# Gate projection pass by seven block products: schedule of the operand splits against the eviction tiles

A Trainium2 kernel in Tile, reviewed for correctness before it was run.

## The reference

~~~python
import jax, jax.numpy as jnp
from jax import lax
import numpy as np
D_MODEL = 1024
BATCH = 1
SEQ = 1024
DEPTH = 1
PLE_DIM = 256
HEAD_DIM = 64
FOX_HEADS = 8
SB_HEADS = 8
FOX_WIDTH = FOX_HEADS * HEAD_DIM
SB_WIDTH = SB_HEADS * HEAD_DIM
D_FF = 2816
Q_BLOCK = 128
EPS = 1e-6
FORGET_BIAS_INIT = 2.0
IN_SIZES = (FOX_WIDTH, FOX_WIDTH, FOX_WIDTH, FOX_HEADS, SB_WIDTH, SB_WIDTH, SB_WIDTH, D_MODEL, D_MODEL)
IN_WIDTH = 3 * FOX_WIDTH + FOX_HEADS + 3 * SB_WIDTH + 2 * D_MODEL
kernel_name = "hybrid_fox_stickbreak_macaron_ple"
def rms_norm(x, g):
    xf = x.astype(jnp.float32)
    y = xf * lax.rsqrt(jnp.mean(xf * xf, axis=-1, keepdims=True) + EPS)
    return (y * g.astype(jnp.float32)).astype(x.dtype)
def swiglu(h, w_gate, w_up, w_down):
    return (jax.nn.silu(h @ w_gate) * (h @ w_up)) @ w_down
def to_blocks(t):
    b, s = t.shape[0], t.shape[1]
    return jnp.moveaxis(t.reshape(b, s // Q_BLOCK, Q_BLOCK, *t.shape[2:]), 1, 0)
def from_blocks(t):
    nb, b = t.shape[0], t.shape[1]
    return jnp.moveaxis(t, 0, 1).reshape(b, nb * Q_BLOCK, -1)
def forgetting_attention(q, k, v, log_f):
    s_len = q.shape[1]
    scale = HEAD_DIM ** -0.5
    F = jnp.cumsum(log_f, axis=1)
    Fk = jnp.transpose(F, (0, 2, 1))[:, :, None, :]
    kpos = jnp.arange(s_len)
    qpos = kpos.reshape(s_len // Q_BLOCK, Q_BLOCK)
    def one_block(args):
        qi, Fi, pi = args
        logits = jnp.einsum('bqhd,bkhd->bhqk', qi, k).astype(jnp.float32) * scale
        logits = logits + jnp.transpose(Fi, (0, 2, 1))[..., None] - Fk
        mask = pi[:, None] >= kpos[None, :]
        logits = jnp.where(mask, logits, -jnp.inf)
        w = jax.nn.softmax(logits, axis=-1)
        return jnp.einsum('bhqk,bkhd->bqhd', w.astype(v.dtype), v)
    out = lax.map(one_block, (to_blocks(q), to_blocks(F), qpos))
    return from_blocks(out)
def stick_breaking_attention(q, k, v):
    s_len = q.shape[1]
    scale = HEAD_DIM ** -0.5
    kpos = jnp.arange(s_len)
    qpos = kpos.reshape(s_len // Q_BLOCK, Q_BLOCK)
    def one_block(args):
        qi, pi = args
        z = jnp.einsum('bqhd,bkhd->bhqk', qi, k).astype(jnp.float32) * scale
        mask = kpos[None, :] < pi[:, None]
        log_beta = jax.nn.log_sigmoid(z)
        log_1m = jnp.where(mask, jax.nn.log_sigmoid(-z), 0.0)
        after = lax.cumsum(log_1m, axis=3, reverse=True) - log_1m
        a = jnp.where(mask, jnp.exp(log_beta + after), 0.0)
        return jnp.einsum('bhqk,bkhd->bqhd', a.astype(v.dtype), v)
    out = lax.map(one_block, (to_blocks(q), qpos))
    return from_blocks(out)
def split_columns(t):
    outs, start = [], 0
    for size in IN_SIZES:
        outs.append(t[..., start:start + size])
        start += size
    return outs
def setup_inputs(seed: int = 0) -> dict:
    key = jax.random.key(seed)
    ks = jax.random.split(key, 24)
    def w(k, shape, fan_in):
        return jax.random.normal(k, shape, jnp.float32) * (fan_in ** -0.5)
    def gain(k, shape):
        return 1.0 + 0.05 * jax.random.normal(k, shape, jnp.float32)
    L = DEPTH
    return {
        "x": jax.random.normal(ks[0], (BATCH, SEQ, D_MODEL), jnp.float32),
        "p": jax.random.normal(ks[1], (DEPTH, BATCH, SEQ, PLE_DIM), jnp.float32),
        "ffn1_norm": gain(ks[2], (L, D_MODEL)),
        "ffn1_w_gate": w(ks[3], (L, D_MODEL, D_FF), D_MODEL),
        "ffn1_w_up": w(ks[4], (L, D_MODEL, D_FF), D_MODEL),
        "ffn1_w_down": w(ks[5], (L, D_FF, D_MODEL), D_FF),
        "mix_norm": gain(ks[6], (L, D_MODEL)),
        "w_in": w(ks[7], (L, D_MODEL, IN_WIDTH), D_MODEL),
        "forget_bias": FORGET_BIAS_INIT + 0.1 * jax.random.normal(ks[8], (L, FOX_HEADS), jnp.float32),
        "q_norm": gain(ks[9], (L, HEAD_DIM)),
        "k_norm": gain(ks[10], (L, HEAD_DIM)),
        "w_branch_fox": w(ks[11], (L, FOX_WIDTH, D_MODEL), FOX_WIDTH),
        "w_branch_sb": w(ks[12], (L, SB_WIDTH, D_MODEL), SB_WIDTH),
        "w_out": w(ks[13], (L, D_MODEL, D_MODEL), D_MODEL),
        "ffn2_norm": gain(ks[14], (L, D_MODEL)),
        "ffn2_w_gate": w(ks[15], (L, D_MODEL, D_FF), D_MODEL),
        "ffn2_w_up": w(ks[16], (L, D_MODEL, D_FF), D_MODEL),
        "ffn2_w_down": w(ks[17], (L, D_FF, D_MODEL), D_FF),
        "ple_norm": gain(ks[18], (L, D_MODEL)),
        "w_ple_gate": w(ks[19], (L, D_MODEL, D_MODEL), D_MODEL),
        "w_ple_proj": w(ks[20], (L, PLE_DIM, D_MODEL), PLE_DIM),
    }
def reference(x, p, ffn1_norm, ffn1_w_gate, ffn1_w_up, ffn1_w_down, mix_norm, w_in,
              forget_bias, q_norm, k_norm, w_branch_fox, w_branch_sb, w_out,
              ffn2_norm, ffn2_w_gate, ffn2_w_up, ffn2_w_down, ple_norm,
              w_ple_gate, w_ple_proj):
    b, s_len, _ = x.shape
    for i in range(DEPTH):
        x = x + 0.5 * swiglu(rms_norm(x, ffn1_norm[i]), ffn1_w_gate[i], ffn1_w_up[i], ffn1_w_down[i])
        h = rms_norm(x, mix_norm[i])
        fq, fk, fv, f_logit, sq, sk, sv, g_fox, g_sb = split_columns(h @ w_in[i])
        fq = rms_norm(fq.reshape(b, s_len, FOX_HEADS, HEAD_DIM), q_norm[i])
        fk = rms_norm(fk.reshape(b, s_len, FOX_HEADS, HEAD_DIM), k_norm[i])
        fv = fv.reshape(b, s_len, FOX_HEADS, HEAD_DIM)
        log_f = jax.nn.log_sigmoid((f_logit + forget_bias[i]).astype(jnp.float32))
        y_fox = forgetting_attention(fq, fk, fv, log_f)
        sq = sq.reshape(b, s_len, SB_HEADS, HEAD_DIM)
        sk = sk.reshape(b, s_len, SB_HEADS, HEAD_DIM)
        sv = sv.reshape(b, s_len, SB_HEADS, HEAD_DIM)
        y_sb = stick_breaking_attention(sq, sk, sv)
        merged = (jax.nn.sigmoid(g_fox) * (y_fox @ w_branch_fox[i])
                  + jax.nn.sigmoid(g_sb) * (y_sb @ w_branch_sb[i]))
        x = x + merged @ w_out[i]
        x = x + 0.5 * swiglu(rms_norm(x, ffn2_norm[i]), ffn2_w_gate[i], ffn2_w_up[i], ffn2_w_down[i])
        x = x + jax.nn.sigmoid(rms_norm(x, ple_norm[i]) @ w_ple_gate[i]) * (p[i] @ w_ple_proj[i])
    return x
_drawn_inputs = setup_inputs
def setup_inputs(seed=0):
    import zlib
    import numpy as np
    out = dict(_drawn_inputs(seed))
    spreads = {}
    factors = {'ffn1_norm': 2.688,
     'forget_bias': 33.536,
     'q_norm': 7.221,
     'k_norm': 7.121,
     'ffn2_norm': 3.37,
     'ple_norm': 56.208}
    for name, (base, spread) in spreads.items():
        noise = np.random.default_rng([zlib.crc32(name.encode()), seed]).standard_normal(out[name].shape)
        drawn = base * np.exp(spread * noise) if base else spread * noise
        out[name] = __import__('jax').numpy.asarray(drawn.astype(out[name].dtype))
    for name, factor in factors.items():
        out[name] = (out[name] * factor).astype(out[name].dtype)
    return out
~~~

## The kernel before

This version deadlocked:

~~~text
DeadlockException: Deadlock detected!
Tile PT_673_5529 (needed by I-5531, InstTensorCopy from kernel.py::1028) is waiting for a slot of tag 'PT' of pool 'sb' (bufs=3); all of that tag's slots are held by PT_617_4990, PT_618_5009, PT_668_5495.
If the tiles on a line above must be live at the same time, raise bufs= for their tag or give some of them another tag.
  line 1632, in kernel: with _tile.TileContext(nc) as tc:
~~~

Parts that the change does not touch are left out, as marked.

~~~python
from contextlib import ExitStack
from itertools import chain as seq, islice
import types
import concourse.bass as bass
import concourse.tile as tile
from concourse import mybir
from concourse._compat import with_exitstack
from concourse.masks import make_identity
F32 = mybir.dt.float32
F32R = mybir.dt.float32r
BF16 = mybir.dt.bfloat16
AF = mybir.ActivationFunctionType
ALU = mybir.AluOpType
AX = mybir.AxisListType
NOSYNC = mybir.DependencyInfo(mybir.DependencyClass.NoSync, mybir.DependencyReason.DATA)
P = 128
S = 1024
D = 1024
FF = 2816
KD = D // P
NT = S // P
NF = FF // 256
HD = 64
NH = 8
EPS = 1e-6
BIG = 1e30
NG = 6
PSUM = {"sc": 3, "pt": 2, "av": 1, "pf": 2}
BUFS = {"X": 2, "H": 4, "RAW": 2, "WH": 3, "WL": 3, "T": 4, "GF": 3, "RN": 3,
        "Q": 2, "KH": 2, "KL": 2, "Y": 2, "PT": 3, "G": 1}
SIZE = {"X": 4096, "H": 4096, "RAW": 1088, "WH": 1088, "WL": 1088, "T": 1024, "GF": 1024, "RN": 1024,
        "Q": 1024, "KH": 1024, "KL": 1024, "Y": 1088, "PT": 1024, "G": 1024}
FQ, FK, FV, FL, SQ, SK, SV, GFOX, GSB = 0, 512, 1024, 1536, 1544, 2056, 2568, 3080, 4104
# ... lines 34 to 40 left out
):
    nc = tc.nc
    cp = ctx.enter_context(tc.tile_pool(name="const", bufs=1))
    st = ctx.enter_context(tc.tile_pool(name="stats", bufs=4))
    sb = ctx.enter_context(tc.tile_pool(name="sb", bufs=2))
    pp = ctx.enter_context(tc.tile_pool(name="pp", bufs=2, space=bass.MemoryType.PSUM))
    dp = ctx.enter_context(tc.tile_pool(name="dram", bufs=1, space=bass.MemoryType.DRAM))
# ... lines 48 to 51 left out
    def slot(tag, shape, dt=F32):
# ... lines 53 to 55 left out
        t = sb.tile([P, SIZE[tag]], dt, tag=tag, bufs=BUFS[tag], name=nm(tag))[0:shape[0], 0:n]
# ... lines 57 to 60 left out
    def stat(shape, tag, bufs=4):
        return st.tile(shape, F32, tag=tag, bufs=bufs, name=nm(tag))
    ring = [0, 0]
    def bank(tag):
        return pp.tile([P, 512], F32, tag=tag, bufs=PSUM[tag], name=nm("ps"))
# ... lines 66 to 75 left out
    def order(key, ins):
        prev = last.get(key)
        if prev is not None and not manual[0]:
            tc.add_manual_dep(ins.ins, prev.ins.name, NOSYNC, reason="order")
# ... lines 80 to 128 left out
    identf = cp.tile([P, P], F32, name="identf")
    make_identity(nc, identf[:])
    mask_fox = cp.tile([P, P], F32, name="mask_fox")
    nc.gpsimd.memset(mask_fox[:], 0.0)
    nc.gpsimd.affine_select(mask_fox[:], mask_fox[:], [[-1, P]], ALU.is_ge, -BIG, base=0, channel_multiplier=1)
    mask_sb = cp.tile([P, P], F32, name="mask_sb")
    nc.gpsimd.memset(mask_sb[:], 0.0)
    nc.gpsimd.affine_select(mask_sb[:], mask_sb[:], [[-1, P]], ALU.is_ge, 1.0, base=-1, channel_multiplier=1)
    mhalf = cp.tile([P, 16], F32, name="mhalf")
    nc.vector.memset(mhalf[:], -0.5)
    gains = cp.tile([P, 4, KD], F32, name="gains")
    xd = dp.tile([2, P, KD, 512], F32, name="x_mid")
    pd = dp.tile([KD, P, S], F32, name="p_proj")
    yd = dp.tile([8, P, S], F32, name="y_pairs")
    gd = dp.tile([16, P, S], F32, name="gates")
    fd = dp.tile([NH, S], F32, name="forget_sums")
    ad = [dp.tile([NF, P, 7, 512], F32, name=f"hidden_{i}") for i in range(2)]
# ... lines 146 to 149 left out
    def combo_begin(X, i, own):
        N = {"x": X, "g": gains[:, i, :], "h": {}}
# ... lines 152 to 227 left out
    PR = ((0, 0, (0, 0)), (1, 1, (0, 0)), (4, 2, (0, 1)), (3, 3, (1, 1)), (6, 4, (0, 1)), (5, 5, (1, 1)), (2, 6, (1, 0)))
# ... lines 229 to 237 left out
    def make_down(wdown, hid, chunks, scale, sum_tags):
        D_ = {}
        OP = {}
        A_ = {}
# ... lines 242 to 326 left out
    def ffn(N, wg, wu, wd, next_gain, resid, hid, tags, entry, tail):
        wsrc = [kp(w[0]) for w in (wg, wu)]
        wdown = wd[0].rearrange("(j k p) n -> k p j n", k=2, p=P)
        LA = 4
# ... lines 331 to 337 left out
        B = {}
# ... lines 339 to 450 left out
        C = {}
# ... lines 452 to 543 left out
        with tc.manual_schedule():
# ... lines 545 to 570 left out
            X = [slot("X", [P, KD, 512]) for _ in range(2)]
# ... lines 572 to 620 left out
    ALT = (("T", "GF"), ("T", "RN"))
    win = w_in[0]
    hT = []
    lfs = cp.tile([P, NT, NH], F32, name="log_f")
    NAT = (("WH", "WL"), ("WH", "WL"))
# ... lines 626 to 688 left out
    def fox_qk_units(pair, cell, col=None, vcell=None, sq_tag="PT"):
# ... lines 690 to 693 left out
        def unit(t):
# ... lines 695 to 704 left out
            N = cell["n"][half]
# ... lines 706 to 719 left out
    def fill_stacks(stacks, ps, cs, gain=None):
        Q, KH, KL = stacks
# ... lines 722 to 734 left out
    def fox_stack_units(cell, hh, out_cell, tag="pf"):
        def unit(half):
# ... lines 737 to 739 left out
            N = cell["n"][half]
# ... lines 741 to 818 left out
    def scores(step, fill, later=None):
        step["pr"] = []
        Q, KH, KL = step["st"]["st"]
        fox = step["fox"]
        for i in (2 * step["c"], 2 * step["c"] + 1):
# ... lines 824 to 826 left out
            T = slot("T", [P, S])
# ... lines 828 to 833 left out
            else:
                G = slot("GF", [P, S])
                R = slot("RN", [P, S])
# ... lines 837 to 874 left out
    def apply(step, fill, later=()):
# ... lines 876 to 908 left out
                mm = [mm[0], mm[2], mm[3], mm[1]]
            for i, (o, lh, r) in enumerate(mm):
                pe(nc.tensor.matmul(o, lh, r, start=(kpair == c and i == 0), stop=(kpair == 0 and i == 3)))
        def turn_and_scan(kpair):
            transposes(kpair)
            if later and kpair == c:
                later.pop(0)()
            fill()
        turn_and_scan(c)
        for kpair in range(c - 1, -1, -1):
            turn_and_scan(kpair)
            values(kpair + 1)
        for part in later:
            part()
        fill()
        values(0)
        Y = step["y"]
        hh = step["head"] % 2
        ys = Y["t"][hh * HD:(hh + 1) * HD, c * 256:(c + 1) * 256]
        nc.scalar.copy(ys, av[HD:P, :256])
        nc.vector.tensor_add(ys, av[0:HD, :256], ys)
        if hh == 1 and c == 3 and step["last"] is False:
            nc.sync.dma_start(yd[Y["idx"]], Y["t"][:])
    FOX_PAIRS = [2, 3, 0, 1]
    mx = {}
    def store_x(X, half):
        for j in range(4):
            nc.sync.dma_start(xd[half][:, 2 * j:2 * j + 2, :], X[half][:, 2 * j:2 * j + 2, :])
    def second_half(N, at, bank1, bank2, tags_):
        first, start, gap = at
        side = {first: [lambda: totals(N, bank1())], start - gap: [lambda: repeat(N)], start: [lambda: spread(N, bank2())]}
        for j in range(4):
            side.setdefault(start + gap * j, []).append(lambda j=j: scaled(N, j, tags_[j]))
            side.setdefault(start + gap * (j + 1), []).append(lambda j=j: high(N, j))
            side.setdefault(start + gap * (j + 2), []).append(lambda j=j: low(N, j))
        return side
    def mix_start():
        mx["v"], mx["qk"] = {}, {}
        mx["u1"] = v_units(FV + 256, NH, mx["v"])
        tags = (("T", "GF"), ("T", "Y"))
        mx["u2"], _ = fox_qk_units(FOX_PAIRS[0], mx["qk"], sq_tag="G")
        q0 = FOX_PAIRS[0] * P
        pieces = [[kp(win)[:, 4 * kh:4 * kh + 4, a:a + n] for a, n in cols] for cols in (((FV + 256, 256 + NH),), ((FQ + q0, P), (FK + q0, P))) for kh in range(2)]
        raws = {}
        def load_v(X):
            raws["v"] = [wraw_load(pieces[kh], 4, 256 + NH, "Y") for kh in range(2)]
        def split_v(X):
            mx["v"]["w"] = [wsplit(raws["v"][kh], 4, 256 + NH, NAT[kh]) for kh in range(2)]
        def load_qk(X):
            raws["qk"] = [wraw_load(pieces[2 + kh], 4, 256) for kh in range(2)]
        def end(X, N):
            hT.extend(halves(N))
            store_x(X, 1)
            for cell in loads[:1]:
                cell[1] = None
            side = second_half(N[1], (38, 80, 15), lambda: bank("pt"), lambda: bank("pt"), ("PT", "PT", "KH", "KH"))
            side[48] = [lambda: mx["qk"].update(w=[wsplit(raws["qk"][kh], 4, 256, tags[kh]) for kh in range(2)])]
            weave(seq(*[g for _, g in mx["u1"][:4] + mx["u2"][:4]]), side)
            gate_pass(N)
        return {3: [load_v], 4: [split_v], 5: [lambda X: store_x(X, 0)], 6: [load_qk], "h": ("Q", "Q", "PT", "KL"), "end": end}
    def gate_pass(N):
        last_n = NG - 1
        seqn = [(0, 1), (0, 2), (1, 1), (1, 2), (0, 5), (1, 5), (0, 6), (1, 6), (0, 7), (1, 7), (0, 3), (0, 4), (1, 3), (1, 4), (2, 1), (2, 2), (2, 6), (2, 5), (2, 7)]
        for n in range(3, last_n):
            seqn += [(n, 1), (n - 1, 4), (n, 2), (n - 1, 3), (n, 6), (n, 5), (n, 7)]
        n = last_n
        seqn += [(n, 1), (n - 1, 4), (n, 6), (n, 5), (n, 7), (n, 4), (n - 1, 3), (n, 2), (n, 3)]
        src = kp(win)
        W, hls, E, B, C, banks = {}, {}, {}, {}, {}, {}
        turn_ = [0]
        def load(n):
            c0 = GFOX + n * 256
            W[n] = {"r": [slot(("KL", "RAW")[n % 2], [P, 4, 256]) for _ in range(2)], "left": 7}
            for kh in range(2):
                nc.sync.dma_start(W[n]["r"][kh][:], src[:, 4 * kh:4 * kh + 4, c0:c0 + 256])
        def part(n, m):
            r = W[n]["r"]
            one, two = slice(0, P), slice(P, 256)
            if m in (6, 7):
                return W[n]["s"][:, 7 - m]
            return {1: r[0][:, :, one], 5: r[0][:, :, two], 2: r[1][:, :, one], 3: r[1][:, :, one], 4: r[1][:, :, two]}[m]
        def sums(n):
            W[n]["s"] = slot("Y", [P, 2, 4, P])
            a11, a21, a22, s3, s2 = part(n, 1), part(n, 5), part(n, 4), part(n, 7), part(n, 6)
            nc.gpsimd.tensor_sub(s3, a11, a21)
            nc.gpsimd.tensor_add(a21, a21, a22)
            nc.gpsimd.tensor_sub(s2, a21, a11)
        def prep(n, m):
            tag = ("WL", "WL", "WL", "WH", "WH", "WH")[turn_[0] % 6]
            turn_[0] += 1
            hl = hls[n, m] = slot(tag, [P, 2, 4, P], F32R)
            split(hl[:, 0], hl[:, 1], part(n, m), nc.scalar, nc.vector)
            if m == 1:
                sums(n)
            if m == 2:
                nc.gpsimd.tensor_sub(part(n, 2), part(n, 2), part(n, 6))
            W[n]["left"] -= 1
            if W[n]["left"] == 0 and n + 2 < NG:
                load(n + 2)
        def right(m, b, k):
            if m in (1, 2, 3):
                return hT[m // 3][b][:, 4 * (m > 1) + k, :]
            t = B[m]
            return t[b + k // 2 * 2][:, k % 2, :] if isinstance(t, list) else t[:, b, k, :]
        def product(n, m):
            key = (n, {1: "b", 6: "b", 7: "b", 4: "b", 2: "a", 5: "d", 3: "d"}[m])
            if m in (1, 2, 5):
                banks[key] = bank({"b": "sc", "a": "pt", "d": "pf"}[key[1]])
            ps, hl, i = banks[key], hls.pop((n, m)), 0
            for a, b in ((0, 0), (1, 0), (0, 1)):
                for k in range(4):
                    pe(nc.tensor.matmul(ps[:], hl[:, a, k, :], right(m, b, k), start=(m in (1, 2, 5) and i == 0), stop=(m in (4, 2, 3) and i == 11), skip_group_check=True))
                    i += 1
            return ps
        def evict(n, m, ps):
            if m == 1:
                E[n] = [slot(t, [P, 2, 512]) for t in (("PT", "G"), ("PT", "PT"))[n % 2]]
            e1, e2 = E[n]
            if m == 1:
                nc.scalar.copy(e1[:, 0, :], ps[:])
            elif m == 6:
                nc.scalar.copy(e1[:, 1, :], ps[:])
            elif m == 7:
                nc.scalar.copy(e2[:, 1, :], ps[:])
                nc.vector.tensor_add(e2[:, 1, :], e2[:, 1, :], banks[n, "d"][:])
                nc.scalar.activation(e2[:, 1, :], e2[:, 1, :], AF.Sigmoid)
            elif m == 4:
                nc.scalar.activation(e2[:, 0, :], ps[:], AF.Sigmoid)
                nc.sync.dma_start(gd[2 * n + 1].rearrange("p (h n) -> p h n", h=2), e2[:])
            else:
                c = 0 if m == 2 else 1
                nc.vector.tensor_add(e1[:, c, :], e1[:, c, :], ps[:])
                nc.scalar.activation(e1[:, c, :], e1[:, c, :], AF.Sigmoid)
                W[n]["e1"] = W[n].get("e1", 0) + 1
                if W[n]["e1"] == 2:
                    nc.sync.dma_start(gd[2 * n].rearrange("p (h n) -> p h n", h=2), e1[:])
        def home(m):
            if m == 5:
                B[m] = slot("X", [P, 2, 4, 512], F32R)
            else:
                B[m] = [slot(t, [P, 2, 512], F32R) for t in {6: ("T", "T", "T", "T"), 7: ("GF", "GF", "RN", "GF"), 4: ("Q", "Q", "KH", "KH")}[m]]
        def pair(m, b, i):
            t = B[m]
            return t[2 * i + b][:] if isinstance(t, list) else t[:, b, 2 * i:2 * i + 2, :]
        def wa(i):
            return N[1]["h"][i]
        def wb(i):
            return N[1]["h"][2 + i]
        def t1(i):
            if i == 0:
                home(5)
            c = C[i] = N[0]["h"][i]
            nc.vector.tensor_sub(c[:], wa(i)[:], c[:])
            nc.scalar.copy(pair(5, 0, i), c[:])
        def l1(i):
            nc.vector.tensor_sub(pair(5, 1, i), C[i][:], f(pair(5, 0, i)))
        def t23(i):
            nc.vector.tensor_sub(wa(i)[:], wb(i)[:], wa(i)[:])
            nc.vector.tensor_sub(wb(i)[:], wb(i)[:], C[i][:])
        def s(i, m, w):
            if m not in B:
                home(m)
            split(pair(m, 0, i), pair(m, 1, i), w(i)[:], nc.scalar, nc.vector)
        def t4(i):
            hi, lo = (hT[0][b][:, 4 + 2 * i:6 + 2 * i, :] for b in range(2))
            nc.vector.tensor_sub(wa(i)[:], f(hi), wb(i)[:])
            nc.vector.tensor_add(wa(i)[:], wa(i)[:], f(lo))
        units = [g for _, g in mx["u1"][4:] + mx["u2"][4:]]
        load(0)
        prep(0, 1)
        t1(0)
        t1(1)
        run(units[0])
        load(1)
        l1(0)
        l1(1)
        run(units[1])
        prep(0, 2)
        t23(0)
        t23(1)
        run(units[2])
        prep(1, 1)
        s(0, 6, wb)
        run(units[3])
        mx["sums"] = forget_logs(slot("WH", [P, 6, NT * NH]))
        s(0, 7, wa)
        run(units[4])
        prep(1, 2)
        t4(0)
        run(units[5])
        run(units[6])
        prep(0, 5)
        run(units[7])
        s(1, 6, wb)
        s(1, 7, wa)
        t4(1)
        LA = 4
        done = {(0, 1), (0, 2), (1, 1), (1, 2), (0, 5)}
        for q, (n, m) in enumerate(seqn):
            evict(n, m, product(n, m))
            if q == 2:
                s(0, 4, wa)
                s(1, 4, wa)
            for x in seqn[q:q + LA + 1]:
                if x not in done:
                    done.add(x)
                    prep(*x)
            if q == 12:
                forget_sums(mx["sums"])
    def attention():
        fox_pairs = FOX_PAIRS
        vf1, vf0, vs0, vs1 = mx["v"], {}, {}, {}
        qk = [mx["qk"]] + [{} for _ in range(3)]
        stacks = [{} for _ in range(16)]
        def fst(h, tag="pt"):
            return fox_stack_units(qk[h // 2], h % 2, stacks[h], tag)
        def sst(h):
            return sb_stack_units(h - 8, stacks[h])
        def run_all(units):
            for _, g in units:
                run(g)
        def mix(u, v):
            k = len(v) // len(u)
            r = []
            for i, a in enumerate(u):
                r.append(a)
                r += v[i * k:(i + 1) * k if i < len(u) - 1 else len(v)]
            return r
        OWN = ("G", "GF")
        c1, c1w = fox_qk_units(fox_pairs[1], qk[1], FV, vf0)
        ga, gaw = g_units(2 * NG, OWN)
        uq, uqw = fox_qk_units(fox_pairs[2], qk[2])
        gb, gbw = g_units(2 * NG + 1, OWN)
        c2, c2w = fox_qk_units(fox_pairs[3], qk[3], SV, vs0)
        gc, gcw = g_units(2 * NG + 2, OWN)
        fetch(c1w[0], c1w[1])
        place(c1w[0], c1w[1])
        fetch(c1w[2])
        place(c1w[2])
        fetch(c1w[3])
        place(c1w[3])
        fs = fst(0)
        run_all([fs[0], c1[0], fs[1], c1[1]])
        c1[5] = at(c1[5], (fetch, [gaw]))
        c1[6] = at(c1[6], (place, [gaw]))
        ga[0] = at(ga[0], (fetch, uqw))
        ga[1] = at(ga[1], (place, uqw))
        uq[3] = at(uq[3], (fetch, [gbw]))
        uq[5] = at(uq[5], (place, [gbw]), (fetch, c2w[:1]))
        uq[7] = at(uq[7], (place, c2w[:1]))
        gb[0] = at(gb[0], (fetch, c2w[1:3]))
        gb[1] = at(gb[1], (place, c2w[1:3]), (fetch, c2w[3:]))
        c2[0] = at(c2[0], (place, c2w[3:]))
        c2[5] = at(c2[5], (fetch, [gcw]))
        c2[6] = at(c2[6], (place, [gcw]))
        u8 = sst(8)
        gc[1] = at(gc[1], (weights, (stacks[8], 1)))
        fill = [c1[2:5], c1[5:], ga + uq[:2], uq[2:], gb + c2[:3], c2[3:], gc, u8]
        u9, uv = sst(9), v_units(SV + 256, 0, vs1)
        fill.append(u9 + uv[:2])
        fill.append(sst(10) + uv[2:4])
        fill.append(sst(11) + uv[4:6])
        fill.append(uv[6:] + sst(12))
        u, gs_ = sst(13), [g_units(m) for m in range(2 * NG + 3, 2 * KD)]
        gs_ = [x for g in gs_ for x in g]
        n = (len(gs_) + 2) // 3
        fill.append(u + gs_[:n])
        fill.append(sst(14) + gs_[n:2 * n])
        fill.append(sst(15) + gs_[2 * n:])
        fox_branch = fox_branch_units()
        fill.append(fox_branch[:8])
        TURNS = {}
        for x in range(1, 8):
            for half in range(2):
                key = (x, 0, 4) if half and x in (2, 4, 6) else (x - 1, 3 if x in (2, 4, 6) else 2 + half, 0)
                TURNS[key] = (x, half)
        fbs = [{} for _ in range(8)]
        def load_fb(h):
            if h < 8:
                head = fox_pairs[h // 2] * 2 + h % 2
                fbs[h]["t"] = slot("GF", [P, S])
                nc.sync.dma_start(fbs[h]["t"][:], fd[head].partition_broadcast(P))
        load_fb(0)
        ys = {}
        prev = None
        for h in range(16):
            fox = h < 8
            if h % 2 == 0:
                idx = fox_pairs[h // 2] if fox else 4 + (h - 8) // 2
                ys[h // 2] = {"t": slot("Y", [P, S]), "idx": idx}
            head = ys[h // 2]["idx"] % 4 * 2 + h % 2
            v = (vf1, vf0, vs0, vs1)[h // 4]
            load_fb(h + 1)
            total = sum(u[0] for u in fill[h])
            state = [0.0 if h else 1.0, 0.0]
            gens = [u[1] for u in fill[h]]
            def take(last=False):
                state[0] += total / 22
                while gens and (last or state[1] < state[0]):
                    cost = next(gens[0], None)
                    if cost is None:
                        gens.pop(0)
                    else:
                        state[1] += cost
            for c in range(4):
                y0, y1 = Y_AT.get((h, c), ((), ()))
                split_y(*y0)
                load_y(*y1)
                step = {"fox": fox, "c": c, "head": head, "st": stacks[h], "v": v, "y": ys[h // 2], "last": h == 15}
                if fox:
                    step["fb"] = fbs[h]
                later = []
                calls = [0]
                def take_and_turn():
                    take()
                    if (h, c, calls[0]) in TURNS:
                        x, half = TURNS[h, c, calls[0]]
                        run(fst(x, "sc" if calls[0] else "av")[half][1])
                    calls[0] += 1
                scores(step, take_and_turn, later if prev is not None else None)
                if prev is not None:
                    apply(prev, take_and_turn, later)
                prev = step
            take(True)
        rest = seq(*[g for _, g in fox_branch[8:]])
        apply(prev, lambda: run(islice(rest, 10)))
        run(rest)
        yt = ys[7]["t"]
        for half in range(2):
            cs = slice(half * 512, half * 512 + 512)
            split(yT[1][0][:, 3, cs], yT[1][1][:, 3, cs], yt[:, cs], nc.scalar, nc.vector)
    yT = []
    A = []
    Y_AT = {(14, 0): ((), range(4)), (14, 3): ((0, 1), ()), (15, 0): ((2, 3), (4, 5, 6)), (15, 1): ((4, 5), ()), (15, 2): ((6,), ())}
    Y_ = {}
    def load_y(*ks):
        for k in ks:
            if k == 0:
                Y_["t"] = slot("X", [P, 4, S])
            nc.sync.dma_start(Y_["t"][:, k % 4, :], yd[k])
    def split_y(*ks):
        for k in ks:
            g, i = divmod(k, 4)
            if i == 0:
                yT.append((slot("H", [P, 4, S], F32R), slot("H", [P, 4, S], F32R)))
            hi, lo = yT[g]
            split(hi[:, i, :], lo[:, i, :], Y_["t"][:, i, :], nc.scalar, nc.vector, True)
    def branch_steps(ps, g, m, half, w):
        i = 0
        for k in range(4):
            for a, b in ((0, 0), (0, 1), (1, 0)):
                pe(nc.tensor.matmul(ps[:], w[a][:, k, :], yT[g][b][:, k, half * 512:half * 512 + 512], start=(i == 0), stop=(i == 11)))
                i += 1
                yield 0.216
    def gated(dst, ps, gate, m, half):
        nc.sync.dma_start(dst, gd[gate * KD + m, :, half * 512:half * 512 + 512])
        nc.vector.tensor_mul(dst, dst, ps[:])
    def fox_branch_units():
        cells = [{} for _ in range(6)]
        for m in range(6):
            add_load(cells[m], lambda m=m: wload([kp(w_branch_fox[0])[:, :, m * P:(m + 1) * P]], 4, P))
        def unit(m, half):
            if half == 0:
                A.append(slot(("Q", "KH", "KL", "Y", "GF", "RN")[m], [P, S]))
            a = A[m]
            ps = bank("pf")
            yield from branch_steps(ps, 0, m, half, weights(cells[m]))
            gated(a[:, half * 512:half * 512 + 512], ps, 0, m, half)
        return [(12 * 0.216, unit(m, half)) for m in range(6) for half in range(2)]
    X = [slot("X", [P, KD, 512]) for _ in range(2)]
    N = []
    def first_entry(F):
        def load_x(half):
            for j in (0, 2, 1, 3) if half else range(4):
                nc.sync.dma_start(X[half][:, 2 * j:2 * j + 2, :], x[half][:, 2 * j:2 * j + 2, :])
        raw = {"p": [slot("T", [P, S]) for _ in range(2)], "w": [slot("Q", [P, D]) for _ in range(2)]}
        src = {"p": kp(p), "w": kp(w_ple_proj[0])}
        op = {"p": slot("H", [P, 2, 2, S], F32R), "w": slot("H", [P, 2, 2, D], F32R)}
        outs = {}
        def load_p(a, k):
            nc.sync.dma_start(raw[a][k][:], src[a][:, k, :])
        def split_p(a, k, h, eng_lo):
            cs = slice(h * 512, h * 512 + 512)
            split(op[a][:, 0, k, cs], op[a][:, 1, k, cs], raw[a][k][:, cs], nc.scalar, eng_lo)
        def project(units, ring):
            banks = [ring() for _ in units]
            i = 0
            for k in range(2):
                for a, b in ((0, 0), (1, 0), (0, 1)):
                    for ps, (m, h) in zip(banks, units):
                        pe(nc.tensor.matmul(ps[:], op["w"][:, b, k, m * P:(m + 1) * P], op["p"][:, a, k, h * 512:h * 512 + 512], start=(i == 0), stop=(i == 5)))
                    i += 1
            for ps, (m, h) in zip(banks, units):
                if m not in outs:
                    outs[m] = slot(("T", "T", "RAW", "RAW", "Y", "Y", "T", "T")[m], [P, S])
                if (m + h) % 2:
                    nc.vector.tensor_copy(outs[m][:, h * 512:h * 512 + 512], ps[:])
                else:
                    nc.scalar.copy(outs[m][:, h * 512:h * 512 + 512], ps[:])
        def store_p(*ms):
            for m in ms:
# ... lines 1310 to 1434 left out
    X, N = ffn(N, ffn1_w_gate, ffn1_w_up, ffn1_w_down, 1, x, ad[0], tags, first_entry, mix_start())
    gain_load(nc.sync, 2, ffn2_norm)
    gain_load(nc.sync, 3, ple_norm)
    gqk = cp.tile([P, 1], F32, name="gqk")
# ... lines 1439 to 1442 left out
    od = dp.tile([4, P, 7, 512], F32, name="branch_sums")
    xm = dp.tile([2, P, KD, 512], F32, name="x_mix")
# ... lines 1445 to 1485 left out
    N = []
    NORM_TAGS = (("PT", "WL", "WL", "WL"), ("GF", "RN", "PT", "PT"), ("GF", "RN", "WH", "PT"))
# ... lines 1488 to 1549 left out
    PLE_W = (NAT + ALT, (("WH", "WL"), ("T", "GF"), ("T", "RN"), ("PT", "PT")))
# ... lines 1551 to 1605 left out
_INS = ["x", "x_tokens", "p", "ffn1_norm", "ffn1_w_gate", "ffn1_w_up", "ffn1_w_down", "mix_norm", "w_in",
        "forget_bias", "q_norm", "k_norm", "w_branch_fox", "w_branch_sb", "w_out", "ffn2_norm",
        "ffn2_w_gate", "ffn2_w_up", "ffn2_w_down", "ple_norm", "w_ple_gate", "w_ple_proj"]
_OUTS = [((2, 128, 8, 512), "float32")]
def kernel(**inputs):
# ... lines 1611 to 1617 left out
    for name in _INS:
# ... lines 1619 to 1627 left out
        args.append(nc.dram_tensor(f"in_{name}_dram", a.shape, _mybir.dt.from_np(a.dtype), kind="ExternalInput").ap())
    for i, (shape, dtype) in enumerate(_OUTS):
        dt = _mybir.dt.from_np(_np.dtype(dtype))
        args.append(nc.dram_tensor(f"out_{i}_dram", shape, dt, kind="ExternalOutput").ap())
# ... lines 1632 to 1637 left out
~~~

## The change

The gate pass computes blocks of the sigmoid gates with seven block products per weight block instead of eight, accumulating partial results in PSUM and collecting four quadrants in two SBUF tiles per block. The change makes the hi/lo split of the fourth right-hand operand, held in the two `wa` tiles, happen one product earlier. The two `PT` slots under `wa` are then free before the second block's eviction tiles ask for them. The `PT` buffer count and the product order stay as they are.

~~~diff
--- before.py
+++ after.py
@@ -1105,9 +1105,9 @@
         LA = 4
         done = {(0, 1), (0, 2), (1, 1), (1, 2), (0, 5)}
         for q, (n, m) in enumerate(seqn):
             evict(n, m, product(n, m))
-            if q == 2:
+            if q == 1:
                 s(0, 4, wa)
                 s(1, 4, wa)
             for x in seqn[q:q + LA + 1]:
                 if x not in done:
~~~

## The check

The check is the build for the chip, then a run in the instruction-level simulator with its race detector on. The run must end, and the outputs must be finite and agree with the reference within bounds. The ways it can end:

A. it passes
B. a data race: two accesses to the same memory (SBUF, PSUM or DRAM) that nothing orders, a PSUM bank conflict among them
C. a semaphore race: a wait that different increments can meet, or an increment or clear that is not ordered with a wait and can change what the wait sees
D. deadlock or hang: instructions wait on each other for ever, whether the build finds the cycle, the simulator stops, or the run times out
E. NaN or inf turns up in an output or on the way
F. wrong values: finite, but they differ from the reference by more than the check allows
G. a read of memory that was never written or still holds another tile's data, or an access out of bounds
H. the build refuses the kernel: no space, an operand or instruction that the hardware rules do not allow, or a check of the builder such as low-precision accumulation
I. the chip stops the program with an error

## The review, before the run

**Slots of `PT` (the reported deadlock).** `second_half(..., ("PT", "PT", "KH", "KH"))` puts `wa(0)` and `wa(1)` in two of the three slots. `E[0][0]` takes the third at q=0.
- The old order wrote `E[1][0]` at q=2, in `evict(1, 1)`, before `s(0, 4, wa)` and `s(1, 4, wa)` had read `wa`.
- Now both splits follow `evict(0, 2)` at q=1, so `evict(1, 1)` finds a free slot. `E[1][1]`, first written at (1,7), q=9, takes the other.
- `E[2][0]` at q=14 follows the last use of `E[0][0]` at (0,3), q=10. `E[3]` at q=19 and q=25 follows (1,3) and (1,4) at q=12 and q=13. `E[4]` and `E[5]` repeat this pattern. The cycle is gone.

**Slots the moved code needs.** `home(4)` takes `Q,Q,KH,KH`. The old `Q` tiles are `C[0..1]`, last read in `t23(1)`. The old `KH` tiles are `wb`, last read in `t4(1)`. Both come before the loop, so this is safe.

**`WH`/`WL`.** The `forget_logs` slot appears to hold one `WH` until q=12, leaving two.
- `prep(1, 5)` at q=1 waits for product (1,2).
- `prep(0, 4)` at q=7 waits for product (1,7) at q=9. That product needs `evict(1, 6)`, which ScalarE runs earlier. There is no cycle.
- The `WL` slots come free in turn: 6, 7 and 8 are released before 12, 13 and 14.

**`G`, `Y`, `KL`/`RAW`.** `E[0][1]` leaves `G` at q=11 and `E[2][1]` enters at q=18. `load(2)` and `load(3)` follow the seventh `prep` of blocks 0 and 1. These are safe.

**PSUM.** Three `sc`, two `pt`, one `av` and two `pf` make eight banks. Bank "b" collects P1, P6, P7, P4, and bank "d" collects P5 then P3. `start` is set only on the first matmul for m = 1, 2, 5, each in its own bank, as the Trainium skill's PSUM page requires. Mid-group reads are ordered by Tile.

**Operand algebra.** T1 = B12−B11, T3 = B22−B12, T2 = B22−T1, and `t4` gives B21−T2. `s(i, 7, wa)` reads T3 before `t4(i)` overwrites it, and `s(i, 4, wa)` reads after. This is still right at q=1.

**Eviction of m = 5: the least trusted place.** The loop runs `evict(n, m, product(n, m))` for every pair, including (0,5) at q=4. `evict` names 1, 6, 7 and 4; everything else goes to `else`, where `c = 0 if m == 2 else 1`. P5 should only stay in bank "d" until (n,7) and (n,3). Instead, m = 5 runs `nc.vector.tensor_add(e1[:, c, :], e1[:, c, :], ps[:])` with c = 1.
- For block 0, `e1[:, 1, :]` is first written by `nc.scalar.copy(e1[:, 1, :], ps[:])` at m = 6, which is q=6. So at q=4 VectorE reads half of a tile in which only `e1[:, 0, :]` has been written.
- That half still holds bytes of the slot's previous `PT` tile. The name `PT_668` shows the tag is well used by then. The simulator refuses such a read. Block 1 does the same at q=5.
- If the read were allowed, the values would still be wrong. `W[n]["e1"]` reaches 2 at m = 5, so `gd[2 * n]` is stored without P3. In blocks 0 and 1 it is also stored without P1+P6. The later m = 3 result makes the count 3 and is never stored. Blocks 2 to 4, with 6 before 5, avoid the stale read but store the wrong quadrant. Block 5 has 6 and 5 before 2, so m = 2 triggers its store, still without P3.

The deadlock stopped the earlier build before any simulation, so this path had never run. Nothing in the change touches it. A new deadlock in the hidden attention code would be found first, but the gate pass tiles are finished by then and nothing visible points to one.

Chances: A 3%, B 2%, C 1%, D 14%, E 6%, F 12%, G 60%, H 1%, I 1%.

Forecast: G.

## The result

The version read memory that it had not written, or went out of bounds.

~~~text
RuntimeError: Attempt to read data for sbuf tensor PT_668_5495 (id: 536) accessed memory that's potentially conflicting with
  - PT_598_4782 (line 56, id: 485)
~~~

## The repair

A later version passed the same check. Against the failing version:

~~~diff
--- before.py
+++ after.py
@@ -1029,19 +1029,19 @@
             elif m == 6:
                 nc.scalar.copy(e1[:, 1, :], ps[:])
             elif m == 7:
                 nc.scalar.copy(e2[:, 1, :], ps[:])
                 nc.vector.tensor_add(e2[:, 1, :], e2[:, 1, :], banks[n, "d"][:])
                 nc.scalar.activation(e2[:, 1, :], e2[:, 1, :], AF.Sigmoid)
             elif m == 4:
                 nc.scalar.activation(e2[:, 0, :], ps[:], AF.Sigmoid)
                 nc.sync.dma_start(gd[2 * n + 1].rearrange("p (h n) -> p h n", h=2), e2[:])
-            else:
+            elif m != 5:
                 c = 0 if m == 2 else 1
                 nc.vector.tensor_add(e1[:, c, :], e1[:, c, :], ps[:])
                 nc.scalar.activation(e1[:, c, :], e1[:, c, :], AF.Sigmoid)
                 W[n]["e1"] = W[n].get("e1", 0) + 1
                 if W[n]["e1"] == 2:
                     nc.sync.dma_start(gd[2 * n].rearrange("p (h n) -> p h n", h=2), e1[:])
         def home(m):
             if m == 5:
                 B[m] = slot("X", [P, 2, 4, 512], F32R)
~~~

## Why

**The fault.** The loop calls `evict(n, m, product(n, m))` for every pair in `seqn`. `evict` names m = 1, 6, 7 and 4. Its last branch is a bare `else:`, meant for m = 2 and m = 3, and m = 5 falls into it. P5 should only stay in PSUM bank "d", where `banks[n, "d"][:]` is added at m = 7 and P3 is accumulated at m = 3.

**Which tile.** The earlier deadlock report names line 1028. The repair's hunk begins at line 1029 with `elif m == 6:`, so line 1028 is `nc.scalar.copy(e1[:, 0, :], ps[:])`. Its waiter PT_673_5529 fits `E[1]` at q=2. The holder PT_668_5495 comes earlier in code order and fits `E[0][0]`, created at q=0. The names between them fit too, if `nm` is one shared counter: G tile, bank for (0, 2), prep(1, 5), bank for (1, 1). The change acts only from q=1, so PT_668_5495 is the same tile in the new message.

**Order of events for block 0.**
- q=0, (0,1): `e1[:, 0, :]` is written. The tile now owns its slot, but half of its columns are unwritten.
- q=1, (0,2): c = 0, so that written half is read and updated. `W[n]["e1"]` becomes 1.
- q=4, (0,5): c = 1, so `nc.vector.tensor_add(e1[:, c, :], e1[:, c, :], ps[:])` reads `e1[:, 1, :]`.
- q=6, (0,6): `nc.scalar.copy(e1[:, 1, :], ps[:])` would be the first proper write of that half.

At q=4 the half still holds bytes of an earlier tile in the slot. The tool calls it PT_598_4782, allocated at line 56 in `slot`.

**A second effect of the same branch (not run).** m = 5 also advances the count, so `gd[2 * n]` would be stored without P3 in every block. In blocks 0 and 1 it would also lack P1+P6. The result of m = 3 would make the count 3 and never be stored.

**The repair.** One line does all of it: `elif m != 5:`. With m = 5 doing nothing, m = 6 always writes `e1[:, 1, :]` before m = 3 adds P5+P3 to it, and the count reaches 2 only after both m = 2 and m = 3. It removes both the stale read and the early store, so it is a cure. A mere zeroing of the half would have left the early store in place. The other lines of the hunk are context. The move from `q == 2` to `q == 1` remains in the repaired version. It let the build get past the deadlock and did not create the bad read.

**Not settled.** The message names neither the reading instruction nor the columns. The q=4 add is the first read in the listed code that can fit. Which earlier use PT_598_4782 was is not shown.

## On a chip

Yes, by the code: with no checker, the add at m = 5 in blocks 0 and 1 would take whatever bytes the slot held, and in every block the gates in `gd[2 * n]` would be stored too early and without P3, so the output would be wrong and nothing in the code shown would report it. No chip run is shown, and no skill page is needed for this.

## The review in hindsight

The review was right on the letter and on the branch at fault; the line and the trip that it named fit the message, which names neither. The step that decided it was sending every m of `seqn` through `evict`: "`evict` names 1, 6, 7 and 4; everything else goes to `else`", and then comparing q=4 with the first write of `e1[:, 1, :]` at q=6. The passing repair changes exactly that branch.

Two supporting sentences are weaker than they sound. "The name `PT_668` shows the tag is well used by then" does not follow: the counting from 668 to 673 fits one counter shared by all tags and banks, so the number says little about `PT`. The `"h": ("Q", "Q", "PT", "KL")` list in `mix_start` was better evidence of an earlier `PT` use. A slot never written before would have held NaN.

"So this path had never run" is also too broad. The deadlock shows that the version before was not simulated; nothing shows what still earlier versions did.

## What to carry to other kernels

When a dispatch on step kinds ends in a bare `else`, list every kind the schedule feeds it and check that each one belongs there, including kinds that should do nothing. For a tile filled in parts, find the first write and the first read of each part in schedule order; writing one half does not make the other half readable. After a deadlock is cured, review all the code behind it afresh, since the stuck build never reached simulation.
